# A change to a kernel

A Trainium2 kernel in raw Bass. Each change is traced through the code before it is run; then its result is given, and at the end why.

## The inputs

From the reference program:

~~~python
D_MODEL = 2048
BATCH = 1
SEQ = 256
DEPTH = 1
HY_WIDTH = D_MODEL // 2
HY_ORDER = 2
FILT_EMB = 33
FILT_BANDS = (FILT_EMB - 1) // 2
FILT_HIDDEN = 64
MIN_DECAY = math.log(1e-2) / 1.5
MAX_DECAY = math.log(1e-2) / 0.3
SG_CHUNK = 128
SG_GROUPS = 8
SG_WIDTH = D_MODEL // 2
SG_HEAD_DIM = SG_WIDTH // SG_GROUPS
N_HY_COLS = 3 * HY_WIDTH
N_SG_COLS = 2 * SG_WIDTH
N_GATE_COLS = 2 * D_MODEL
N_IN = N_HY_COLS + N_SG_COLS + N_GATE_COLS
N_EXPERT_GROUPS = 4
EXPERTS_PER_GROUP = 4
N_EXPERTS = N_EXPERT_GROUPS * EXPERTS_PER_GROUP
TOP_K_INNER = 2
D_EXPERT = D_MODEL // 4
EPS = 1e-6
kernel_name = 'hybrid_hyena_sgu_hmoe_encoder'
~~~

The reference program's inputs, by name, type and shape:

~~~text
x: float32 [1, 256, 2048]
g_mix: float32 [1, 2048]
w_in: float32 [1, 2048, 9216]
b_in: float32 [1, 9216]
conv_w: float32 [1, 3, 3072]
conv_b: float32 [1, 3072]
filt_w1: float32 [1, 33, 64]
filt_b1: float32 [1, 64]
filt_w2: float32 [1, 64, 64]
filt_b2: float32 [1, 64]
filt_w3: float32 [1, 64, 4096]
filt_freq: float32 [1, 64]
hy_skip: float32 [1, 2, 1024]
sg_ln_g: float32 [1, 1024]
sg_ln_b: float32 [1, 1024]
sg_w: float32 [1, 8, 128, 128]
sg_b: float32 [1, 8, 128]
w_hy_out: float32 [1, 1024, 2048]
w_sg_out: float32 [1, 1024, 2048]
w_out: float32 [1, 2048, 2048]
g_ffn: float32 [1, 2048]
w_rg: float32 [1, 2048, 4]
b_rg: float32 [1, 4]
w_re: float32 [1, 4, 2048, 4]
b_re: float32 [1, 4, 4]
w_gate: float32 [1, 16, 2048, 512]
w_up: float32 [1, 16, 2048, 512]
w_down: float32 [1, 16, 512, 2048]
g_final: float32 [2048]
~~~

## The kernel

This version passes the check below. Parts that the changes do not touch are left out, as marked.

~~~python
import math
from contextlib import ExitStack
import concourse.bass as bass
from concourse import mybir
F32 = mybir.dt.float32
F32R = mybir.dt.float32r
I32 = mybir.dt.int32
ACT = mybir.ActivationFunctionType
ALU = mybir.AluOpType
AX = mybir.AxisListType.X
P = 128
L = 256
TB = L // P
D = 2048
KD = D // P
W = D // 2
CT = W // P
N = 512
HALVES = W // N
C_U = 3 * W
C_GHY = 5 * W
C_GSG = 7 * W
EMB, HID = 33, 64
GROUPS, PER = 4, 4
# ... lines 25 to 30 stand in the diff
PI_HI = 6.28125
PI_LO = 2.0 * math.pi - PI_HI
GATHER_AT, GATHER_BANK = [81, 84, 87, 90], [3, 0, 1, 3]
GATE_AT = [0] + [16 + 24 * e for e in range(PER - 1)]
DOWN_AT = [32 + 24 * e for e in range(PER - 1)] + [88]
A8, B8, C8, D8, E8, M8 = 0, 4, 10, 16, 22, 26
def static_le(value, bound):
    return isinstance(value, int) and value <= bound
def build(nc, x, w_in, w_hy_out, w_sg_out, w_out, w_gate, w_up, w_down, b_in, filt_w3, hy_skip,
          ln_g, ln_b, g_ffn, g_final, b_router,
          g_mix_c, conv_w_c, conv_b_c, b_hy_c, filt_w1, filt_w2, filt_vec, sg_w_t, sg_b_t, w_router,
          zpos, decay, dft, idft, ident_in, before_in, ones_in, slots_in, rank_in, out):
    ctx = ExitStack()
    with ctx:
        def sb(name, shape, dt=F32):
            return ctx.enter_context(nc.sbuf_tensor(name, shape, dt))
        def sem(name):
            return ctx.enter_context(nc.semaphore(name))
# ... lines 49 to 63 left out
        ident = sb("ident", [P, P])
        before = sb("before", [P, P])
        ones = sb("ones", [P, P])
        slots = sb("slots", [P, CAP])
        rank = sb("rank", [P, TB, 4])
        bias = sb("bias", [P, 2, N])
        conv_w = sb("conv_w", [P, 3 * CT, 3])
        conv_b = sb("conv_b", [P, 3 * CT])
        b_hy = sb("b_hy", [P, 3 * CT])
        g_mix = sb("g_mix", [P, KD])
        fvec = sb("fvec", [P, 4])
        sgb = sb("sgb", [P, CT])
        wr = sb("wr", [P, KD, 20])
        brt = sb("brt", [P, TB, 20])
        stat = sb("stat", [P, 64])
        var = sb("var", [P, 4, TB])
        rstd = sb("rstd", [P, 4, TB])
        minus_half = sb("minus_half", [P, TB])
        (x_tok,), (prod_y, k_resp), (zt, zpad), (x2_tok,) = region(
            "region_x", TB * D,
            [("x_tok", [P, TB, D], F32)],
            [("prod_y", [P, 4, N], F32), ("k_resp", [P, 4, N], F32)],
            [("zt", [P, TB, N], F32), ("zpad", [P, 4, L + 2], F32)],
            [("x2_tok", [P, TB, D], F32)])
# ... lines 88 to 96 left out
        sil, prod, perm, perm_t, _, y_hi, y_lo, act_hi, act_lo = moe
        (dft_f, dft_i, dec, w3s, hp_skip), (lng, lnb, sgw), filt_mem, (gl_row,) = region(
# ... lines 99 to 102 left out
            [("filt_a", [P, L], F32), ("filt_b", [P, L], F32), ("filt_c", [P, L], F32), ("w1s", [EMB, HID], F32),
             ("w2s", [HID, P], F32), ("zp", [EMB, L], F32)],
            [("gl_row", [P, D], F32)])
        filt_a, filt_b, filt_c, w1s, w2s, zp = filt_mem
        vt = z_all[:, 0]
        a2 = sb("a2", [P, 2, L])
        sig = sb("sig", [P, TB, N])
        oh = sb("oh", [P, 12, TB, 4])
        posi = sb("posi", [P, 9, TB])
        comb = sb("comb", [P, TB, 4])
        combg = sb("combg", [P, 4])
        lesel = sb("lesel", [P, TB, 16])
        logits = sb("logits", [P, TB, 20])
        rounds = sb("rounds", [P, 1], I32)
# ... lines 117 to 122 stand in the diff
            "conv_done", "dve_order", "f_arg", "f_mm", "f_sin", "filt_in", "filt_mm", "ga_hi", "ga_lo", "ga_mm",
            "gelu_done", "gf_in", "gl_in", "h3_in_0", "h3_in_1", "h_ev_act", "h_ev_dve", "h_ready", "h_tr",
            "h_norm", "half_in", "hsd_ready", "inv_mm", "k_mm", "k_ready", "ln_done", "m_hi", "m_lo", "m_t", "merged_ready",
# ... lines 126 to 133 stand in the diff
                self.eng, self.s, self.base, self.k = eng, s, 0, 0
            def link(self, ins):
                ins.then_inc(self.s, 1)
                self.k += 1
                self.eng.wait_ge(self.s, self.base + self.k)
            def enter(self, base):
                self.base, self.k = base, 0
        feat_hi_k = feat_hi[:].rearrange("p (k t) -> p k t", k=KD)
        feat_lo_k = feat_lo[:].rearrange("p (k t) -> p k t", k=KD)
# ... lines 143 to 146 left out
        xg_hi = mid_hi[:].rearrange("p (k s) -> p k s", k=KD)
        xg_lo = mid_lo[:].rearrange("p (k s) -> p k s", k=KD)
        wide_t = wide[:].rearrange("p (b d) -> p b d", b=TB)
        vt_c = vt.rearrange("p (c t) -> p c t", c=CT)
        z_flat = z_all[:].rearrange("p r n -> p (r n)")
        def pair(c):
            return bank[:, 2 * (c % 2):2 * (c % 2) + 2, :]
        block = ctx.enter_context(nc.Block())
        @block.sync
        def _(sp):
            def load(idx8, u, src):
                n = 8 * idx8 + u - RAW + 1
                if not static_le(n, 0):
                    sp.wait_ge(lo_done, n)
                sp.dma_start(raw[:, u % RAW], src).then_inc(ld[u % RAW], 16)
# ... lines 162 to 169 stand in the diff
                if c >= 2:
                    sp.wait_ge(S["biased"], c - 1)
                bias_chunk(c % 2, C_U + c * N)
                for u in range(8):
                    load(A8 + c, u, win[u, :, :, C_U + c * N:C_U + (c + 1) * N])
# ... lines 175 to 177 left out
            with sp.Fori(2, 6) as c:
                for u in range(8):
                    load(B8 + c, u, win[u, :, :, bass.ds((c - 2) * N, N)])
            def gate_turns(p8, col, proj, biased):
                with sp.Fori(1, 3) as o:
                    for h in range(2):
                        sp.wait_ge(S["biased"], 2 * o + (biased + h - 3))
                        at = sp.snap((2 * o + h) * N)
# ... lines 186 to 192 left out
            sp.wait_ge(S["ot_ready"], 5)
            for b in range(TB):
                sp.dma_start(x2_tok[:, b], x[0, b * P:(b + 1) * P]).then_inc(S["x_again"], 16)
# ... lines 196 to 198 left out
            def expert(i8, pos, e, kinds):
                for kind in kinds:
                    if kind in "gu":
                        w = (w_gate if kind == "g" else w_up)[0]
                        for u in range(8):
                            src = w[bass.ds(e, 1), u * UK * P:(u + 1) * UK * P, :].rearrange(
# ... lines 205 to 207 left out
                    else:
                        for c in range(4):
                            for u in range(2):
                                src = w_down[0][bass.ds(e, 1), u * UK * P:(u + 1) * UK * P,
# ... lines 212 to 223 left out
            sp.wait_ge(S["route_ready"], 1)
# ... lines 225 to 228 left out
            for b in range(TB):
                sp.wait_ge(S["y_out"], b + 1)
                sp.dma_start(out[0, b * P:(b + 1) * P], wide_t[:, b]).then_inc(S["out_done"], 16)
            sp.wait_ge(S["out_done"], 16 * TB)
        @block.gpsimd
        def _(pool):
            pool.memset(minus_half[:], -0.5).then_inc(S["half_in"], 1)
            pool.wait_ge(S["half_in"], 1)
            for n in range(4):
                pool.wait_ge(S["var_ready"], n + 1)
                pool.tensor_tensor(rstd[:, n], var[:, n], minus_half[:], ALU.pow).then_inc(S["rstd_ready"], 1)
        @block.scalar
        def _(act):
            order = Order(act, S["act_order"])
            def split_hi(i8, u, nxt=None):
                act.wait_ge(ld[u % RAW], 16 * (i8 + u // RAW) + 16)
                n = 8 * i8 + u - SPLIT + 1
                if not static_le(n, 0):
                    act.wait_ge(unit_done, n)
                nc.scalar.activation(w_hi[:, u % SPLIT], raw[:, u % RAW], ACT.Copy).then_inc(hi_done, 1)
            def splits(i8, lo_, hi_, hooks={}):
                for u in range(lo_, hi_):
# ... lines 251 to 281 stand in the diff
                                     ACT.Gelu).then_inc(S["gelu_done"], 1)
# ... lines 283 to 295 stand in the diff
                    ins = nc.scalar.activation(zpad[:, j, 1:L + 1], bank[:, 4 + j // 2, (j % 2) * L:(j % 2 + 1) * L],
                                               ACT.Identity, bias=b_hy[:, bass.ds(4 * c + j, 1)])
                ins.then_inc(S["zpad_ready"], 1)
            def mix_evac_hi():
                act.wait_ge(S["ysg_t"], 1)
                for q in range(4):
                    nc.scalar.activation(mid_hi[:, q * N:(q + 1) * N], bank[:, 4 + q], ACT.Copy).then_inc(S["ysg_hi"], 1)
            def ln_load():
                act.wait_ge(S["a2_ready"], 1)
                act.dma_start(lng[:], ln_g.partition_broadcast(P)).then_inc(S["sg_in"], 16)
                act.dma_start(lnb[:], ln_b.partition_broadcast(P)).then_inc(S["sg_in"], 16)
                act.dma_start(sgw[:], sg_w_t).then_inc(S["sg_in"], 16)
            def table_load():
# ... lines 309 to 316 stand in the diff
                for p in range(2):
                    splits(B8 + 2 * h + p, 4, 12, {6: [lambda: z_bias(2 * h + p - 1)],
                                                   11: [lambda: z_evac(2 * h + p, p)]})
            z_bias(5)
            def h3_load(o, h):
                w3v = filt_w3[0].rearrange("h (d o n) -> d h o n", d=2, o=2)
                for d in range(2):
                    act.dma_start(w3s[d * HID:(d + 1) * HID, :],
# ... lines 325 to 328 left out
            def v_evac(o):
                for q in range(4):
                    act.wait_ge(S["v_t"], 4 * o + q + 1)
                    c, b = 4 * (q // 2), q % 2
                    nc.scalar.activation(v_tok[:, b, c * P:(c + 4) * P], bank[:, 4 + q], ACT.Copy
                                         ).then_inc(S["vtok_ready"], 1)
            def k_evac(s):
                act.wait_ge(S["k_mm"], s + 1)
                for q in range(2):
                    ins = nc.scalar.activation(k_resp[:, 2 * q:2 * q + 2], bank[:, 4 + 2 * q:6 + 2 * q], ACT.Copy)
                ins.then_inc(S["k_ready"], 1)
            def sigmoid(n):
                act.wait_ge(S["biased"], n + 5)
                nc.scalar.activation(sig[:], sig[:], ACT.Sigmoid).then_inc(S["sig_ready"], 1)
# ... lines 343 to 357 left out
            nc.scalar.activation(yhy_hi[:], vt, ACT.Copy).then_inc(S["yhy_hi_s"], 1)
            def m_evac(n, dst):
                act.wait_ge(S["m_t"], n + 1)
                for q in range(2):
                    ins = nc.scalar.activation(dst[:, q * N:(q + 1) * N], bank[:, 4 + q], ACT.Copy)
                ins.then_inc(S["m_hi"], 1)
# ... lines 364 to 368 left out
            act.wait_ge(S["yhy_lo_s"], 1)
            act.dma_start(gf_row[:], g_ffn.partition_broadcast(P)).then_inc(S["gf_in"], 16)
            act.wait_ge(S["h3_in_0"], 192)
            act.dma_start(gl_row[:], g_final.partition_broadcast(P)).then_inc(S["gl_in"], 16)
            m_evac(2, feat_hi[:, 2 * N:4 * N])
            def square(c):
                act.wait_ge(S["x_mid"], c + 1)
                for b in range(TB):
                    nc.scalar.activation(sig[:, b], x2_tok[:, b, c * N:(c + 1) * N], ACT.Square,
                                         accum_out=stat[:, 48 + 4 * b + c:49 + 4 * b + c]).then_inc(S["sumsq2"], 1)
            def h_evac(c):
                act.wait_ge(S["h_tr"], c + 1)
                nc.scalar.activation(h_t[:, 4 * c:4 * c + 2].rearrange("p k t -> p (k t)"), bank[:, 4],
                                     ACT.Copy).then_inc(S["h_ev_act"], 1)
# ... lines 383 to 387 left out
            square(3)
            h_evac(3)
            act.wait_ge(S["rstd_ready"], 3)
            act.wait_ge(S["h_tr"], 4)
# ... lines 392 to 397 stand in the diff
            nc.scalar.activation(oh[:, 1], oh[:, 0], ACT.Exp).then_inc(S["r_exp"], 1)
            act.wait_ge(S["r_m12"], 1)
            nc.scalar.activation(stat[:, 16:18], stat[:, 14:16], ACT.Exp).then_inc(S["r_exp2"], 1)
            def gather_evac(n, q, src):
                act.wait_ge(S["ga_mm"], 4 * n + q + 1)
# ... lines 403 to 415 stand in the diff
                    act.wait_ge(unit_done, 8 * i8 + (90 + 2 * q))
                    y_evac(q)
                def perm_evac():
                    act.wait_ge(S["perm_tr"], i + 1)
                    act.wait_ge(S["sc_mm"], 8 * i + 8)
                    nc.scalar.activation(perm_t[:], bank[:, 3, 0:L], ACT.Copy).then_inc(S["perm_t_s"], 1)
                def silu(e):
# ... lines 423 to 425 left out
                    else:
                        act.wait_ge(S["ga_lo"], 4 * i + 4)
                    nc.scalar.activation(sil[:], bank[:, 0], ACT.Silu).then_inc(S["silu_done"], 1)
                def act_split_hi(e):
# ... lines 430 to 432 left out
                    nc.scalar.activation(act_hi[:, e % 2], bank[:, 2], ACT.Copy).then_inc(S["act_hi_s"], 1)
# ... lines 434 to 449 left out
            y_evac(2)
            y_evac(3)
            act.wait_ge(S["moe_done"], 1)
            for b in range(TB):
                nc.scalar.activation(wide_t[:, b], x2_tok[:, b], ACT.Square,
                                     accum_out=stat[:, 20 + b:21 + b]).then_inc(S["sumsq3"], 1)
        @block.vector
        def _(dve):
# ... lines 458 to 460 left out
            def splits(i8, lo_, hi_, hooks={}):
                for u in range(lo_, hi_):
                    dve.wait_ge(hi_done, 8 * i8 + u + 1)
                    V.tensor_tensor(w_lo[:, u % SPLIT], raw[:, u % RAW], w_hi[:, u % SPLIT],
                                    ALU.subtract).then_inc(lo_done, 1)
                    for f in hooks.get(u, ()):
# ... lines 467 to 480 stand in the diff
                                     ALU.add, ALU.mult))
                link(V.tensor_scalar(filt_c[0:h], filt_b[0:h], 1.0 / (2.0 * math.pi), MAGIC, ALU.mult, ALU.add))
                link(V.tensor_scalar(filt_c[0:h], filt_c[0:h], MAGIC, None, ALU.subtract))
# ... lines 484 to 498 stand in the diff
                dve.wait_ge(S["gelu_done"], 4)
                for b in range(TB):
                    for s in range(2):
                        link(V.bn_stats(oh_flat[:, 6 * s:6 * s + 6], wide_t[:, b, W + s * N:W + (s + 1) * N]))
                    link(V.bn_aggr(stat[:, 8 + 2 * b:10 + 2 * b], oh_flat[:, 0:12]))
                V.tensor_scalar(var[:, 1], moments[:, :, 1], EPS, None, ALU.add).then_inc(S["var_ready"], 1)
            def layer_norm(b):
                dve.wait_ge(S["sg_in"], 48)
                dve.wait_ge(S["rstd_ready"], 2)
                v = wide_t[:, b, W:2 * W]
                link(V.tensor_scalar(v, v, moments[:, b, 0:1], rstd[:, 1, b:b + 1], ALU.subtract, ALU.mult))
                link(V.tensor_tensor(v, v, lng[:], ALU.mult))
                V.tensor_tensor(v, v, lnb[:], ALU.add).then_inc(S["ln_done"], 1)
            oh_flat = oh[:].rearrange("p a b c -> p (a b c)")
            def mix():
                dve.wait_ge(S["mix_done"], 1)
                for g in range(8):
                    V.scalar_tensor_tensor(wide_t[:, :, g * P:(g + 1) * P],
                                           bank[:, 4 + g // 2, (g % 2) * L:(g % 2 + 1) * L].rearrange(
                                               "p (b k) -> p b k", b=TB),
                                           sgb[:, g:g + 1], wide_t[:, :, g * P:(g + 1) * P],
                                           ALU.add, ALU.mult).then_inc(S["ysg"], 1)
            def mix_evac_lo():
                for q in range(4):
                    dve.wait_ge(S["ysg_hi"], q + 1)
                    V.tensor_tensor(mid_lo[:, q * N:(q + 1) * N], bank[:, 4 + q], mid_hi[:, q * N:(q + 1) * N],
# ... lines 525 to 530 stand in the diff
                for tap in range(3):
                    for j in range(4):
                        z = zpad[:, j, tap:tap + L]
                        if tap == 0:
                            ins = V.tensor_scalar(dst[:, j], z, w[:, j, 0:1], cb[:, j:j + 1], ALU.mult, ALU.add)
                        else:
                            ins = V.scalar_tensor_tensor(dst[:, j], z, w[:, j, tap:tap + 1], dst[:, j],
                                                         ALU.mult, ALU.add)
# ... lines 539 to 549 stand in the diff
                order.enter(k0 + 4 * (h - 1))
                for p in range(2):
                    splits(B8 + 2 * h + p, 4, 12, {6: [lambda: conv(2 * h + p - 1)]})
                assert order.k == 4
            order.enter(k0 + 8)
# ... lines 555 to 558 left out
            def h_evac(s, o, h):
                dve.wait_ge(S["filt_mm"], s + 1)
                dve.wait_ge(S[f"h3_in_{h}"], 64 * o + 64)
                link(V.tensor_tensor(prod_y[:, 0:2], bank[:, 4:6], dec[:], ALU.mult))
                link(V.tensor_tensor(prod_y[0:1, 0], prod_y[0:1, 0], hp_skip[:], ALU.add))
                V.tensor_tensor(prod_y[:, 2:4], bank[:, 6:8], dec[:], ALU.mult).then_inc(S["hsd_ready"], 1)
            def products(s):
                dve.wait_ge(S["u_mm"], s + 1)
# ... lines 567 to 569 left out
                link(V.tensor_tensor(prod_y[:, 0:2], uc, kc, ALU.mult))
                link(V.tensor_tensor(sig[:], us, ks, ALU.mult))
                link(V.tensor_tensor(prod_y[:, 0:2], prod_y[:, 0:2], sig[:], ALU.subtract))
                link(V.tensor_tensor(prod_y[:, 2:4], uc, ks, ALU.mult))
                link(V.tensor_tensor(sig[:], us, kc, ALU.mult))
                V.tensor_tensor(prod_y[:, 2:4], prod_y[:, 2:4], sig[:], ALU.add).then_inc(S["y_ready"], 1)
                dve.wait_ge(S["y_ready"], s + 1)
            def ot(s, o, h):
                dve.wait_ge(S["inv_mm"], s + 1)
                dst = z_flat[:, h * 4 * L:(h + 1) * 4 * L]
                src = bank[:, 4:6].rearrange("p b n -> p (b n)")
                V.tensor_tensor(dst, src, z_flat[:, bass.ds(o * CT * L + (CT + 4 * h) * L, 4 * L)],
                                ALU.mult).then_inc(S["ot_ready"], 1)
# ... lines 583 to 589 stand in the diff
                dst = wide_t[:, :, bass.ds(chunk * N, N)]
                if add:
                    link(V.tensor_tensor(sig[:], bank[:, 2:4], sig[:], ALU.mult))
                    V.tensor_tensor(dst, dst, sig[:], ALU.add).then_inc(S["merged_ready"], 1)
                else:
                    V.tensor_tensor(dst, bank[:, 2:4], sig[:], ALU.mult).then_inc(S["merged_ready"], 1)
            def gate_done(i8, u):
                dve.wait_ge(unit_done, 8 * i8 + u)
            def turn(i8, n0, t0, o, add, extra):
# ... lines 599 to 602 left out
                def p0():
                    gate_done(i8, 12)
                    merge(n0, 2 * o, add)
# ... lines 606 to 618 left out
            k0 = order.base + order.k
# ... lines 620 to 631 left out
            dve.wait_ge(S["yhy_hi_s"], 1)
            V.tensor_tensor(yhy_lo[:], vt, yhy_hi[:], ALU.subtract).then_inc(S["yhy_lo_s"], 1)
            def m_evac(n, hi, lo):
                dve.wait_ge(S["m_hi"], n + 1)
                for q in range(2):
                    ins = V.tensor_tensor(lo[:, q * N:(q + 1) * N], bank[:, 4 + q], hi[:, q * N:(q + 1) * N],
                                          ALU.subtract)
                ins.then_inc(S["m_lo"], 1)
# ... lines 640 to 643 left out
            def residual(c):
# ... lines 645 to 649 left out
                dst = x2_tok[:, :, cols]
                V.tensor_tensor(dst, bank[:, 2 * (c % 2):2 * (c % 2) + 2], dst, ALU.add).then_inc(S["x_mid"], 1)
                dve.wait_ge(S["x_mid"], c + 1)
                for b in range(TB):
                    ins = V.tensor_tensor(wide_t[:, b, cols], x2_tok[:, b, cols], gf_row[:, cols], ALU.mult)
# ... lines 655 to 672 left out
            for b in range(TB):
                ins = V.scalar_tensor_tensor(logits[:, b], bank[:, 6 + b, 0:20], rstd[:, 2, b:b + 1], brt[:, b],
# ... lines 675 to 688 left out
            def make_perm(i):
                pv = posi[:, bass.ds(i, 1), :].rearrange("p i b -> p (i b)")
                for b in range(TB):
                    ins = V.tensor_scalar(perm[:, b], slots[:], pv[:, b:b + 1], None, ALU.is_equal)
                ins.then_inc(S["perm_ready"], 1)
# ... lines 694 to 731 left out
            link(V.tensor_tensor(comb[:], comb[:], oh[:, 7], ALU.add))
            dve.sem_inc(S["route_ready"], 1)
            def gather_evac(n, q, src):
                dve.wait_ge(S["ga_hi"], 4 * n + q + 1)
                V.tensor_tensor(mid_lo[:, q * N:(q + 1) * N], bank[:, src], mid_hi[:, q * N:(q + 1) * N],
                                ALU.subtract).then_inc(S["ga_lo"], 1)
            def y_evac(n, q):
                dve.wait_ge(S["yg_hi"], 4 * n + q + 1)
                V.tensor_tensor(y_lo[:, q * N:(q + 1) * N], bank[:, 4 + q], y_hi[:, q * N:(q + 1) * N],
                                ALU.subtract).then_inc(S["yg_lo"], 1)
            def scatter_add(n, s, src):
                dve.wait_ge(S["sc_mm"], 8 * n + s + 1)
                dst = x2_tok[:, s % 2, (s // 2) * N:(s // 2 + 1) * N]
                V.tensor_tensor(dst, bank[:, src], dst, ALU.add).then_inc(S["sc_add"], 1)
            def combg_copy(n):
                dve.wait_ge(S["comb_mm"], n + 1)
# ... lines 748 to 758 stand in the diff
                    dve.wait_ge(unit_done, 8 * i8 + GATE_AT[e] + 16)
                    if e:
                        dve.wait_ge(S["act_t"], PER * i + e)
                    else:
                        dve.wait_ge(S["combg_s"], i + 1)
                    V.scalar_tensor_tensor(prod[:], bank[:, 1], combg[:, e:e + 1], sil[:],
                                           ALU.mult, ALU.mult).then_inc(S["prod_done"], 1)
                def act_split_lo(e):
                    dve.wait_ge(S["act_hi_s"], PER * i + e + 1)
                    V.tensor_tensor(act_lo[:, e % 2], bank[:, 2], act_hi[:, e % 2],
                                    ALU.subtract).then_inc(S["act_lo_s"], 1)
# ... lines 770 to 772 left out
                hooks = {1: [lambda: y_evac(i, 2)], 3: [lambda: y_evac(i, 3)], 60: [next_perm],
                         84: [lambda: combg_copy(i + 1)], 93: [lambda: y_evac(i + 1, 0)], 95: [lambda: y_evac(i + 1, 1)]}
# ... lines 775 to 800 left out
            dve.wait_ge(S["rstd_ready"], 4)
            for b in range(TB):
                V.scalar_tensor_tensor(wide_t[:, b], x2_tok[:, b], rstd[:, 3, b:b + 1], gl_row[:],
                                       ALU.mult, ALU.mult).then_inc(S["y_out"], 1)
        @block.tensor
        def _(pe):
            mm = nc.tensor.matmul
            def gemm(i8, u0, n, lhs, acc, hooks={}, rows=TB, start=True, stop=True, k0=0, kend=None):
                hi, lo = lhs
                for u in range(n):
                    pe.wait_ge(lo_done, 8 * i8 + u0 + u + 1)
                    s = (u0 + u) % SPLIT
                    for j in range(UK):
                        k = k0 + UK * u + j
                        first, last_k = start and u == 0 and j == 0, stop and u == n - 1 and j == UK - 1
                        for b in range(rows):
                            cols = slice(b * P, (b + 1) * P)
                            mm(acc[b], hi[:, k, cols], w_hi[:, s, j], start=first, stop=False)
                            mm(acc[b], hi[:, k, cols], w_lo[:, s, j], start=False, stop=False)
                            last = mm(acc[b], lo[:, k, cols], w_hi[:, s, j], start=False, stop=last_k)
                    last.then_inc(unit_done, 1)
                    for f in hooks.get(u0 + u, ()):
                        f()
                return last
            def acc(p):
                return [bank[:, 2 * p], bank[:, 2 * p + 1]]
# ... lines 827 to 852 stand in the diff
                pe.wait_ge(S["zpad_ready"], 1)
                pe.wait_ge(S["f_arg"], 2)
                for g in range(8):
                    last = mm(bank[:, 4 + g // 2, (g % 2) * L:(g % 2 + 1) * L].rearrange("p (b k) -> p b k", b=TB),
                              sgw[:, g], wide_t[:, :, W + g * P:W + (g + 1) * P], start=True, stop=True)
                last.then_inc(S["mix_done"], 1)
            def sgu_transpose():
                pe.wait_ge(S["ysg"], 8)
                for k in range(CT):
                    for b in range(TB):
                        last = nc.tensor.transpose(bank[:, 4 + k // 2, (k % 2) * L + b * P:(k % 2) * L + (b + 1) * P],
                                                   wide_t[:, b, k * P:(k + 1) * P], ident[:])
                last.then_inc(S["ysg_t"], 1)
            def z_transpose(c):
                pe.wait_ge(S["zt_ready"], c + 1)
                if isinstance(c, int) and c == 0:
                    pe.wait_ge(S["f_arg"], 2)
                else:
                    pe.wait_ge(S["zpad_ready"], c)
                    pe.wait_ge(S["ysg_lo"], 4)
                for j in range(4):
                    for b in range(TB):
                        last = nc.tensor.transpose(bank[:, 4 + j // 2, (j % 2) * L + b * P:(j % 2) * L + (b + 1) * P],
                                                   zt[:, b, j * P:(j + 1) * P], ident[:])
                last.then_inc(S["z_t"], 1)
            pe.wait_ge(S["biased"], 3)
            gemm(B8, 0, 8, feat, acc(0), {})
            pe.wait_ge(S["biased"], 4)
            gemm(B8 + 1, 0, 8, feat, acc(1), {1: [lambda: z_transpose(0)], 4: [sgu_mix]})
            sgu_transpose()
            with pe.Fori(1, 3) as h:
                for p in range(2):
                    pe.wait_ge(S["zt_ready"], 2 * h + p - 1)
                    gemm(B8 + 2 * h + p, 0, 8, feat, acc(p), {2: [lambda: z_transpose(2 * h + p - 1)]})
            z_transpose(5)
            def v_transpose(o):
                pe.wait_ge(S["ot_ready"], 2 * o + 1)
                for q in range(4):
                    c, b = 4 * (q // 2), q % 2
                    for j in range(4):
                        last = nc.tensor.transpose(bank[:, 4 + q, j * P:(j + 1) * P],
                                                   vt_c[:, c + j, b * P:(b + 1) * P], ident[:])
                    last.then_inc(S["v_t"], 1)
            def filt(s, o, h):
                pe.wait_ge(S["h3_in_%d" % h], 64 * o + 64)
                if h == 0:
                    pe.wait_ge(S["vtok_ready"], 4 * o + 4)
                else:
                    pe.wait_ge(S["ot_ready"], 2 * o + 2)
                for d in range(2):
                    for b in range(TB):
                        last = mm(bank[:, 4 + 2 * d + b], a2[:, d, b * P:(b + 1) * P], w3s[:], start=True, stop=True)
                last.then_inc(S["filt_mm"], 1)
            def transform(rhs_c, rhs_s):
                for f in range(4):
                    rhs = rhs_c if f < 2 else rhs_s
                    for b in range(TB):
                        last = mm(bank[:, 4 + f], dft_f[:, b, f * P:(f + 1) * P], rhs[b], start=b == 0, stop=b == TB - 1)
# ... lines 911 to 915 left out
            def spectrum(s, h):
                pe.wait_ge(S["k_ready"], s + 1)
                v = [v_tok[:, b, h * N:(h + 1) * N] for b in range(TB)]
                transform(v, v).then_inc(S["u_mm"], 1)
            def inverse(s):
                pe.wait_ge(S["y_ready"], s + 1)
                for j in range(4):
                    for f in range(4):
                        last = mm(bank[:, 4 + j // 2, (j % 2) * L:(j % 2 + 1) * L], prod_y[:, f, j * P:(j + 1) * P],
                                  dft_i[:, f], start=f == 0, stop=f == 3)
                last.then_inc(S["inv_mm"], 1)
            def turn(i8, n0, o, proj, hooks):
                pe.wait_ge(S["biased"], n0 + 4)
# ... lines 929 to 931 left out
                pe.wait_ge(S["biased"], n0 + 5)
# ... lines 933 to 935 left out
            pe.wait_ge(S["zt_ready"], 6)
            pe.wait_ge(S["ysg_lo"], 4)
# ... lines 938 to 948 left out
            def m_transpose(n, chunk):
                pe.wait_ge(S["yhy_lo_s"], 1)
                if not static_le(n, 0):
                    pe.wait_ge(S["m_lo"], n)
                for j in range(4):
                    for b in range(TB):
                        last = nc.tensor.transpose(bank[:, 4 + j // 2, (j % 2) * L + b * P:(j % 2) * L + (b + 1) * P],
                                                   wide_t[:, b, chunk * N + j * P:chunk * N + (j + 1) * P], ident[:])
                last.then_inc(S["m_t"], 1)
# ... lines 958 to 963 left out
            def h_transpose(c):
# ... lines 965 to 968 left out
                for j in range(4):
                    for b in range(TB):
                        k = 4 * c + j
                        last = nc.tensor.transpose(bank[:, 4 + j // 2, (j % 2) * L + b * P:(j % 2) * L + (b + 1) * P],
# ... lines 973 to 978 stand in the diff
                    for k in range(4 * c, 4 * c + 4):
                        last = mm(bank[:, 6 + b, 0:20], h_t[:, k, b * P:(b + 1) * P], wr[:, k],
                                  start=k == 0, stop=k == KD - 1)
                return last
# ... lines 983 to 991 left out
            for c in range(4):
                if c >= 2:
                    pe.wait_ge(S["x_mid"], c - 1)
# ... lines 995 to 1002 left out
            router(3).then_inc(S["r_mm"], 1)
# ... lines 1004 to 1008 left out
            mm(bank[:, 2, 64:68], ones[:], oh[:, 2, 1], start=False, stop=True).then_inc(S["pos_mm"], 1)
            def gather(n, q, dst):
                for kk in range(4):
                    k = 4 * q + kk
                    for b in range(TB):
                        last = mm(bank[:, dst, kk * CAP:(kk + 1) * CAP], wide_t[:, b, k * P:(k + 1) * P], perm[:, b],
                                  start=b == 0, stop=b == TB - 1)
                last.then_inc(S["ga_mm"], 1)
            def comb_gather(n):
                pe.wait_ge(S["perm_ready"], n + 1)
                for b in range(TB):
                    last = mm(bank[:, 2, 0:4], perm[:, b], comb[:, b], start=b == 0, stop=b == TB - 1)
                last.then_inc(S["comb_mm"], 1)
# ... lines 1022 to 1032 left out
            def group(i8, i):
# ... lines 1034 to 1041 left out
                def act_transpose(e):
# ... lines 1043 to 1049 left out
                    for k in range(4):
                        last = nc.tensor.transpose(bank[:, 2, k * P:(k + 1) * P], prod[:, k * P:(k + 1) * P], ident[:])
# ... lines 1052 to 1065 left out
                def perm_transpose():
                    pe.wait_ge(S["sc_add"], 8 * i + 8)
                    for b in range(TB):
                        last = nc.tensor.transpose(bank[:, 3, b * P:(b + 1) * P], perm[:, b], ident[:])
# ... lines 1070 to 1130 left out
def kernel(**inputs):
# ... lines 1132 to 1141 left out
    laid.update(
        ln_g=a["sg_ln_g"], ln_b=a["sg_ln_b"], g_ffn=a["g_ffn"], g_final=a["g_final"][None],
        b_router=np.tile(np.concatenate([a["b_rg"][0], a["b_re"][0].reshape(-1)])[None], (1, TB)).reshape(1, TB, 20),
        g_mix_c=cols(a["g_mix"][0]),
        conv_w_c=np.stack([cols(a["conv_w"][0, j], vfirst) for j in range(3)], axis=-1),
        conv_b_c=cols(a["conv_b"][0], vfirst),
        b_hy_c=cols(a["b_in"][0, :3 * W], vfirst),
        filt_w1=a["filt_w1"],
        filt_w2=np.concatenate([a["filt_w2"][0]] * 2, axis=1),
        filt_vec=np.stack([np.tile(a["filt_freq"][0], 2), np.tile(a["filt_b1"][0], 2), np.tile(a["filt_b2"][0], 2),
                           np.repeat(np.array([1.0, -1.0], np.float32), HID)], axis=1),
        sg_w_t=a["sg_w"][0].transpose(2, 0, 1),
        sg_b_t=a["sg_b"][0].T,
        w_router=np.concatenate([a["w_rg"][0], a["w_re"][0].transpose(1, 0, 2).reshape(D, -1)], axis=1)
# ... lines 1156 to 1167 left out
~~~

## The check

Each version is built for the chip and then run in the instruction-level simulator with its race detector on. The run must end, and the outputs must be finite and agree with the reference within bounds. A version can fail by a data race, a semaphore race, a deadlock, NaN or inf, wrong values, a read of memory that it has not written, or a refusal by the build. The simulator fills memory that was never written with NaN and refuses most reads of bytes that still belong to an earlier tile.

## Change 1, to the kernel above

~~~diff
--- before.py
+++ after.py
@@ -25,6 +25,7 @@
 FE = D // 4
 CAP = 128
 EPS = 1e-6
+CONSTS = 10
 UK = 2
 RAW, SPLIT = 8, 4
 MAGIC = 1.5 * 2.0 ** 23
@@ -117,6 +118,7 @@
         bank = ctx.enter_context(nc.psum_tensor("bank", [P, 8, N], F32))
         ld = [sem(f"weights_loaded_{i}") for i in range(RAW)]
         hi_done, lo_done, unit_done = sem("hi_done"), sem("lo_done"), sem("unit_done")
+        x_in = [sem(f"x_in_{c}") for c in range(D // N)]
         bias_in = [sem("bias_in_0"), sem("bias_in_1")]
         S = {n: sem(n) for n in (
             "a2_ready", "act_hi_s", "act_lo_s", "act_order", "act_t", "biased", "comb_mm", "combg_s", "consts_in",
@@ -126,8 +128,8 @@
             "mix_done", "moe_done", "oh_ready", "ot_ready", "out_done", "perm_ready", "perm_t_s",
             "perm_tr", "pos_mm", "prod_done", "r_exp", "r_exp2", "r_log", "r_m12", "r_mm", "route_ready",
             "rstd_ready", "sc_add", "sc_mm", "sg_in", "sig_ready", "silu_done", "sumsq", "sumsq2", "sumsq3",
-            "tables_in", "u_mm", "v_t", "var_ready", "vtok_ready", "x_again", "x_in", "x_mid", "xr", "xr_hi",
-            "xr_lo", "xr_t", "y_out", "y_ready", "yg_hi", "yg_lo", "yhy_hi_s", "yhy_lo_s", "ysg", "ysg_hi", "ysg_lo",
+            "ident_ready", "g_mix_in", "tables_in", "u_mm", "v_t", "var_ready", "vtok_ready", "x_again", "x_mid", "x_hi",
+            "x_lo", "x_t", "y_out", "y_ready", "yg_hi", "yg_lo", "yhy_hi_s", "yhy_lo_s", "ysg", "ysg_hi", "ysg_lo",
             "ysg_t", "z_t", "zpad_ready", "zt_ready")}
         class Order:
             def __init__(self, eng, s):
@@ -162,8 +164,9 @@
             def rows(w):
                 return w.rearrange("(u j p) n -> u p j n", j=UK, p=P)
             win, why, wsg, wo = rows(w_in[0]), rows(w_hy_out[0]), rows(w_sg_out[0]), rows(w_out[0])
-            for b in range(TB):
-                sp.dma_start(x_tok[:, b], x[0, b * P:(b + 1) * P]).then_inc(S["x_in"], 16)
+            for c in range(D // N):
+                sp.dma_start(x_tok[:, :, c * N:(c + 1) * N],
+                             x[0].rearrange("(b p) d -> p b d", p=P)[:, :, c * N:(c + 1) * N]).then_inc(x_in[c], 16)
             def bias_chunk(k, col):
                 sp.dma_start(bias[:, k], b_in[0:1, bass.ds(col, N)].partition_broadcast(P)).then_inc(bias_in[k], 16)
             for c in range(4):
@@ -251,31 +254,26 @@
                     split_hi(i8, u)
                     for f in hooks.get(u, ()):
                         f()
-            for dst, src in ((ident, ident_in), (g_mix, g_mix_c), (conv_w, conv_w_c), (conv_b, conv_b_c),
-                             (b_hy, b_hy_c), (fvec, filt_vec), (before, before_in), (ones, ones_in),
-                             (slots, slots_in), (rank, rank_in), (sgb, sg_b_t), (wr, w_router)):
-                act.dma_start(dst[:], src).then_inc(S["consts_in"], 16)
-            n_const = 12
-            act.dma_start(brt[:], b_router.partition_broadcast(P)).then_inc(S["consts_in"], 16)
-            n_const += 1
-            for dst, src in ((w1s, filt_w1[0]), (w2s, filt_w2), (zp, zpos)):
-                act.dma_start(dst[:], src).then_inc(S["filt_in"], 16)
-            act.wait_ge(S["x_in"], 16 * TB)
-            for b in range(TB):
-                nc.scalar.activation(wide_t[:, b], x_tok[:, b], ACT.Square,
-                                     accum_out=stat[:, b:b + 1]).then_inc(S["sumsq"], 1)
-            act.wait_ge(S["rstd_ready"], 1)
-            for b in range(TB):
-                nc.scalar.activation(wide_t[:, b], x_tok[:, b], ACT.Copy,
-                                     scale=rstd[:, 0, b:b + 1]).then_inc(S["xr"], 1)
-            act.wait_ge(S["consts_in"], 16 * n_const)
-            for q in range(KD // 2):
-                act.wait_ge(S["xr_t"], q + 1)
+            act.dma_start(ident[:], ident_in).then_inc(S["ident_ready"], 16)
+            act.dma_start(g_mix[:], g_mix_c).then_inc(S["g_mix_in"], 16)
+            def filter_load():
+                for dst, src in ((fvec, filt_vec), (w1s, filt_w1[0]), (w2s, filt_w2), (zp, zpos)):
+                    act.dma_start(dst[:], src).then_inc(S["filt_in"], 16)
+            def consts_load():
+                for dst, src in ((conv_w, conv_w_c), (conv_b, conv_b_c), (b_hy, b_hy_c), (sgb, sg_b_t),
+                                 (before, before_in), (ones, ones_in), (slots, slots_in), (rank, rank_in),
+                                 (wr, w_router), (brt, b_router.partition_broadcast(P))):
+                    act.dma_start(dst[:], src).then_inc(S["consts_in"], 16)
+            def x_evac(q):
+                act.wait_ge(S["x_t"], q + 1)
                 for j in range(2):
                     k = 2 * q + j
                     ins = nc.scalar.activation(feat_hi_k[:, k], bank[:, 4 + q % 4, j * L:(j + 1) * L], ACT.Copy,
                                                scale=g_mix[:, k:k + 1])
-                    ins.then_inc(S["xr_hi"], 1)
+                    ins.then_inc(S["x_hi"], 1)
+            def x_square(b):
+                nc.scalar.activation(wide_t[:, b], x_tok[:, b], ACT.Square,
+                                     accum_out=stat[:, b:b + 1]).then_inc(S["sumsq"], 1)
             def gelu(c):
                 act.wait_ge(S["biased"], c + 1)
                 nc.scalar.activation(wide_t[:, 0:2, bass.ds(c * N, N)], wide_t[:, 0:2, bass.ds(c * N, N)],
@@ -283,13 +281,14 @@
             def filter_sine(n, dst):
                 act.wait_ge(S["f_arg"], n)
                 nc.scalar.activation(dst, filt_c[0:HID if n == 1 else P], ACT.Sin).then_inc(S["f_sin"], 1)
-            filter_sine(1, filt_a[0:HID])
-            filter_sine(2, a2[:, 0])
             def z_evac(c, parity):
                 act.wait_ge(unit_done, 8 * (B8 + c) + 8)
-                nc.scalar.activation(zt[:], pair(parity), ACT.Copy).then_inc(S["zt_ready"], 1)
+                for b in range(TB):
+                    ins = nc.scalar.activation(zt[:, b], pair(parity)[:, b], ACT.Copy, scale=rstd[:, 0, b:b + 1])
+                ins.then_inc(S["zt_ready"], 1)
             def z_bias(c):
                 act.wait_ge(S["z_t"], c + 1)
+                act.wait_ge(S["consts_in"], 16 * CONSTS)
                 if not static_le(c, 0):
                     act.wait_ge(S["conv_done"], c)
                 for j in range(4):
@@ -309,8 +308,13 @@
                 act.wait_ge(S["mix_done"], 1)
                 act.dma_start(dft_f[:], dft).then_inc(S["tables_in"], 16)
                 act.dma_start(dft_i[:], idft).then_inc(S["tables_in"], 16)
+            act.wait_ge(S["g_mix_in"], 16)
+            x_evac(0)
             splits(A8, 0, 52, {
-                7: [ln_load], 12: [lambda: gelu(0)], 20: [lambda: gelu(1)], 28: [lambda: gelu(2)],
+                **{u: [lambda u=u: x_evac(u + 1)] for u in range(7)},
+                7: [filter_load, lambda: x_square(0)], 8: [lambda: x_square(1)], 9: [consts_load],
+                12: [lambda: gelu(0)], 14: [lambda: filter_sine(1, filt_a[0:HID])],
+                18: [lambda: filter_sine(2, a2[:, 0])], 22: [ln_load], 20: [lambda: gelu(1)], 28: [lambda: gelu(2)],
                 36: [lambda: gelu(3)], 43: [lambda: z_evac(0, 0)], 45: [lambda: z_bias(0)],
                 49: [table_load], 51: [lambda: z_evac(1, 1), mix_evac_hi]})
             with act.Fori(1, 3) as h:
@@ -392,6 +396,7 @@
             for b in range(TB):
                 nc.scalar.activation(wide_t[:, b], wide_t[:, b], ACT.Copy,
                                      scale=rstd[:, 2, b:b + 1]).then_inc(S["h_norm"], 1)
+            act.wait_ge(S["r_mm"], 1)
             nc.scalar.activation(perm_t[:, 0:P], ident[:], ACT.Copy, scale=0.0)
             nc.scalar.activation(perm_t[:, P:2 * P], ident[:], ACT.Copy, scale=0.0).then_inc(S["perm_t_s"], 1)
             act.wait_ge(S["r_log"], 1)
@@ -403,13 +408,14 @@
                 nc.scalar.activation(mid_hi[:, q * N:(q + 1) * N], bank[:, src], ACT.Copy).then_inc(S["ga_hi"], 1)
             def y_evac(q):
                 nc.scalar.activation(y_hi[:, q * N:(q + 1) * N], bank[:, 4 + q], ACT.Copy).then_inc(S["yg_hi"], 1)
+            for q in range(2):
+                nc.scalar.activation(y_hi[:, q * N:(q + 1) * N], x2_tok[:, 0, q * N:(q + 1) * N], ACT.Copy
+                                     ).then_inc(S["yg_hi"], 1)
             for q in range(4):
                 gather_evac(0, q, 4 + q)
-            act.wait_ge(S["ga_lo"], 4)
-            y_evac(0)
-            y_evac(1)
             def group(i8, i):
                 def y_evac_last(q):
+                    act.wait_ge(S["ga_lo"], 4 * i + 4)
                     act.wait_ge(unit_done, 8 * i8 + (2 * q - 6))
                     y_evac(q)
                 def y_evac_here(q):
@@ -467,14 +473,15 @@
                         f()
             def mean_square(n, src):
                 V.tensor_scalar(var[:, n], src, 1.0 / D, EPS, ALU.mult, ALU.add).then_inc(S["var_ready"], 1)
-            dve.wait_ge(S["sumsq"], TB)
-            mean_square(0, stat[:, 0:2])
-            for q in range(KD // 2):
+            def x_evac(q):
+                dve.wait_ge(S["x_hi"], 2 * q + 2)
                 for j in range(2):
                     k = 2 * q + j
-                    dve.wait_ge(S["xr_hi"], 2 * q + 2)
                     V.scalar_tensor_tensor(feat_lo_k[:, k], bank[:, 4 + q % 4, j * L:(j + 1) * L], g_mix[:, k:k + 1],
-                                           feat_hi_k[:, k], ALU.mult, ALU.subtract).then_inc(S["xr_lo"], 1)
+                                           feat_hi_k[:, k], ALU.mult, ALU.subtract).then_inc(S["x_lo"], 1)
+            def x_norm():
+                dve.wait_ge(S["sumsq"], TB)
+                mean_square(0, stat[:, 0:2])
             def filter_arg(n, h, bcol):
                 dve.wait_ge(S["f_mm"], n)
                 link(V.tensor_scalar(filt_b[0:h], bank[0:h, 4, 0:L], fvec[0:h, bcol:bcol + 1], fvec[0:h, 0:1],
@@ -484,15 +491,16 @@
                 link(V.scalar_tensor_tensor(filt_b[0:h], filt_c[0:h], -PI_HI, filt_b[0:h], ALU.mult, ALU.add))
                 link(V.scalar_tensor_tensor(filt_b[0:h], filt_c[0:h], -PI_LO, filt_b[0:h], ALU.mult, ALU.add))
                 V.tensor_scalar(filt_c[0:h], filt_b[0:h], math.pi, -math.pi, ALU.min, ALU.max).then_inc(S["f_arg"], 1)
-            filter_arg(1, HID, 1)
-            filter_arg(2, P, 2)
-            dve.wait_ge(S["f_sin"], 2)
-            V.tensor_scalar(a2[:, 1], a2[:, 0], fvec[:, 3:4], None, ALU.mult).then_inc(S["a2_ready"], 1)
+            def filter_sign():
+                dve.wait_ge(S["f_sin"], 2)
+                V.tensor_scalar(a2[:, 1], a2[:, 0], fvec[:, 3:4], None, ALU.mult).then_inc(S["a2_ready"], 1)
             def sg_add(c, par):
                 dve.wait_ge(unit_done, 8 * (A8 + c) + 8)
                 dve.wait_ge(bias_in[par], 16 * (c // 2 + 1))
+                dve.wait_ge(S["rstd_ready"], 1)
                 for b in range(TB):
-                    ins = V.tensor_tensor(wide_t[:, b, c * N:(c + 1) * N], pair(par)[:, b], bias[:, par], ALU.add)
+                    ins = V.scalar_tensor_tensor(wide_t[:, b, c * N:(c + 1) * N], pair(par)[:, b],
+                                                 rstd[:, 0, b:b + 1], bias[:, par], ALU.mult, ALU.add)
                 ins.then_inc(S["biased"], 1)
             moments = stat[:, 8:12].rearrange("p (b m) -> p b m", m=2)
             def ln_moments():
@@ -525,6 +533,7 @@
                                     ALU.subtract).then_inc(S["ysg_lo"], 1)
             def conv(c):
                 dve.wait_ge(S["zpad_ready"], c + 1)
+                dve.wait_ge(S["consts_in"], 16 * CONSTS)
                 dst = z_flat[:, bass.ds(c * 4 * L, 4 * L)].rearrange("p (j t) -> p j t", j=4)
                 w = conv_w[:, bass.ds(4 * c, 4), :]
                 cb = conv_b[:, bass.ds(4 * c, 4)]
@@ -539,11 +548,18 @@
                     if tap < 2:
                         link(ins)
                 ins.then_inc(S["conv_done"], 1)
-            link(V.memset(zpad[:, :, 0:1], 0.0))
-            link(V.memset(zpad[:, :, L + 1:L + 2], 0.0))
+            def pad_borders():
+                link(V.memset(zpad[:, :, 0:1], 0.0))
+                link(V.memset(zpad[:, :, L + 1:L + 2], 0.0))
             hooks = {8 * c + 11: [lambda c=c: sg_add(c, c % 2)] for c in range(4)}
-            hooks.update({37: [ln_moments], 39: [lambda: layer_norm(0)], 41: [lambda: layer_norm(1)],
+            hooks.update({32: [pad_borders], 37: [ln_moments], 39: [lambda: layer_norm(0)], 41: [lambda: layer_norm(1)],
                           45: [lambda: conv(0)], 47: [mix], 51: [mix_evac_lo]})
+            hooks.update({u: [lambda u=u: x_evac(u + 1)] for u in range(7)})
+            hooks[9] = [x_norm]
+            hooks[14] = [lambda: filter_arg(1, HID, 1)]
+            hooks[18] = [lambda: filter_arg(2, P, 2)]
+            hooks[20] = [filter_sign]
+            x_evac(0)
             splits(A8, 0, 52, hooks)
             k0 = order.base + order.k
             with dve.Fori(1, 3) as h:
@@ -583,7 +599,8 @@
             def gate_add(n, par, turn):
                 dve.wait_ge(bias_in[par], 16 * (turn + 3))
                 for b in range(TB):
-                    ins = V.tensor_tensor(sig[:, b], bank[:, b], bias[:, par], ALU.add)
+                    ins = V.scalar_tensor_tensor(sig[:, b], bank[:, b], rstd[:, 0, b:b + 1], bias[:, par],
+                                                 ALU.mult, ALU.add)
                 ins.then_inc(S["biased"], 1)
             def merge(n, chunk, add):
                 dve.wait_ge(S["sig_ready"], n + 1)
@@ -748,11 +765,12 @@
                 if not static_le(n, 0):
                     dve.wait_ge(S["prod_done"], PER * n)
                 V.tensor_copy(combg[:], bank[:, 2, 0:4]).then_inc(S["combg_s"], 1)
+            dve.wait_ge(S["r_mm"], 1)
+            for q in range(2):
+                V.tensor_copy(y_lo[:, q * N:(q + 1) * N], x2_tok[:, 0, q * N:(q + 1) * N]).then_inc(S["yg_lo"], 1)
             for q in range(4):
                 gather_evac(0, q, 4 + q)
             combg_copy(0)
-            y_evac(0, 0)
-            y_evac(0, 1)
             def group(i8, i):
                 def product(e):
                     dve.wait_ge(S["silu_done"], PER * i + e + 1)
@@ -827,26 +845,33 @@
             feat = (feat_hi_k, feat_lo_k)
             mid = (mid_hi_k, mid_lo_k)
             yhy = (yhy_hi_k, yhy_lo_k)
-            n_const = 13
-            pe.wait_ge(S["consts_in"], 16 * n_const)
-            pe.wait_ge(S["xr"], TB)
-            for q in range(KD // 2):
+            def x_transpose(q):
+                if q % 2 == 0:
+                    pe.wait_ge(x_in[q // 2], 16)
                 if q >= 4:
-                    pe.wait_ge(S["xr_lo"], 2 * (q - 4) + 2)
+                    pe.wait_ge(S["x_lo"], 2 * (q - 4) + 2)
                 for j in range(2):
                     for b in range(TB):
                         k = 2 * q + j
                         last = nc.tensor.transpose(bank[:, 4 + q % 4, j * L + b * P:j * L + (b + 1) * P],
-                                                   wide_t[:, b, k * P:(k + 1) * P], ident[:])
-                last.then_inc(S["xr_t"], 1)
-            pe.wait_ge(S["xr_lo"], KD)
-            pe.wait_ge(S["filt_in"], 48)
-            mm(bank[0:HID, 4, 0:L], w1s[:], zp[:], start=True, stop=True).then_inc(S["f_mm"], 1)
-            pe.wait_ge(S["f_sin"], 1)
-            mm(bank[:, 4, 0:L], w2s[:], filt_a[0:HID], start=True, stop=True).then_inc(S["f_mm"], 1)
-            for c in range(4):
-                if c >= 2:
-                    pe.wait_ge(S["biased"], c - 1)
+                                                   x_tok[:, b, k * P:(k + 1) * P], ident[:])
+                last.then_inc(S["x_t"], 1)
+            def filter_first():
+                pe.wait_ge(S["filt_in"], 64)
+                mm(bank[0:HID, 4, 0:L], w1s[:], zp[:], start=True, stop=True).then_inc(S["f_mm"], 1)
+            def filter_second():
+                pe.wait_ge(S["f_sin"], 1)
+                mm(bank[:, 4, 0:L], w2s[:], filt_a[0:HID], start=True, stop=True).then_inc(S["f_mm"], 1)
+            pe.wait_ge(S["ident_ready"], 16)
+            for q in range(4):
+                x_transpose(q)
+            for u in range(8):
+                pe.wait_ge(S["x_lo"], 2 * u + 2)
+                gemm(A8, u, 1, feat, acc(0), {u: [lambda: x_transpose(u + 4)] if u < 4 else []},
+                     start=u == 0, stop=u == 7, k0=UK * u)
+            gemm(A8 + 1, 0, 8, feat, acc(1), {2: [filter_first], 6: [filter_second]})
+            for c in range(2, 4):
+                pe.wait_ge(S["biased"], c - 1)
                 gemm(A8 + c, 0, 8, feat, acc(c % 2))
             def sgu_mix():
                 pe.wait_ge(S["ln_done"], TB)
@@ -973,6 +998,7 @@
                                                    wide_t[:, b, k * P:(k + 1) * P], ident[:])
                 last.then_inc(S["h_tr"], 1)
             def router(c):
+                pe.wait_ge(S["consts_in"], 16 * CONSTS)
                 pe.wait_ge(S["h_ev_act"], c + 1)
                 pe.wait_ge(S["h_ev_dve"], c + 1)
                 for b in range(TB):
~~~

### Trace

1. The hunks, in order.
- `CONSTS = 10` is added.
- The semaphores `x_in[0..3]`, `ident_ready`, `g_mix_in`, `x_hi`, `x_lo` and `x_t` replace `x_in` and the `xr` family.
- Sync loads `x_tok` by column chunk instead of by token block.
- Scalar start: constants are split over four semaphores, `x_evac` and `x_square` become hooks, and the `xr` normalisation is gone. The filter sines move into hooks.
- `z_evac` scales by `rstd[:, 0]`, and `z_bias` waits for `consts_in`.
- Scalar routing tail: an `r_mm` wait comes before `perm_t`, the first two `y_hi` quarters come from `x2_tok`, and `y_evac_last` gains a `ga_lo` wait.
- Vector: `x_evac`, `x_norm`, the filter steps and `pad_borders` become hooks. `sg_add` and `gate_add` multiply by `rstd`, `conv` waits for constants, and `y_lo` is seeded from `x2_tok`.
- Tensor: `x_tok` is transposed directly and interleaved with units 0 to 7, the filter matmuls are hooks of A8+1, and `router` waits for constants.

2. Arithmetic. Normalisation by token commutes with the projection, since g_mix acts on the contraction index. After the projection, tokens lie on partitions, so `rstd[:, 0, b:b + 1]` is the right per-partition scalar. Is any projection left unscaled? `sg_add` gives acc*rstd+bias, and `gate_add` does the same. `z_evac` scales before the transpose and `z_bias` adds `b_hy` afterwards. The three kinds of input column are covered, and the bias is never scaled.

3. Input loading. `x[0].rearrange("(b p) d -> p b d")` puts token b*128+p at partition p, block b, as before. Each `x_in[c]` has one DMA, so 16 means landed. Chunk c covers k = 4c..4c+3, which are q = 2c and 2c+1. `if q % 2 == 0: pe.wait_ge(x_in[q // 2], 16)` covers both.

4. Transposes and PSUM, q = 0, 4, 7.
- q=0 writes bank 4, `x_t` becomes 1, Scalar evacuates k=0,1 and `x_hi` becomes 2. Vector waits for 2 and `x_lo` becomes 2.
- q=4 reuses bank 4 and waits `x_lo` >= 2.
- q=7 reuses bank 7 and waits `x_lo` >= 8, which is the end of q=3.
- The Scalar and Vector reads of one bank are separated by `dve.wait_ge(S["x_hi"], 2 * q + 2)`. The PSUM collision warning in the Trainium skill on the partial sum buffer is met. The open accumulation sits in banks 0 and 1, so transposes in banks 4 to 7 do not touch its bits.

5. One-unit `gemm` calls. For u=0, `start` is true and k=0,1. For u=3, k0=6, s=3, it waits `lo_done` 4, and neither start nor stop is set. For u=7, k=14,15 and `stop` is true. Hook key `u` equals u0+0, so `x_transpose(u + 4)` fires for u<4. Features are guarded by `x_lo` >= 2u+2.

6. Can the interleave lock? Scalar runs x_evac(0), split 0, x_evac(1), and so on. At hook 3 it needs `x_t` 5, given after unit 0. Unit 0 needs `lo_done` 1 and `x_lo` 2, both from before Vector's hook 0. At hook 6 Scalar needs `x_t` 8, given after unit 3, which needs `lo_done` 4 and `x_lo` 8. Split 6 itself needs only `unit_done` 3. It proceeds.

7. Filter and statistics.
- Squares at Scalar hooks 7 and 8 feed Vector hook 9, then `var_ready`, Pool, and `rstd_ready` 1. Vector needs that at hook 11.
- `filter_first` runs after unit 10. Vector hook 14 gives `f_arg` 1, Scalar hook 14 gives `f_sin` 1, and Tensor after unit 14 gives `f_mm` 2. Hooks 18 follow, then Vector hook 20 gives `a2_ready`, and Scalar hook 22 loads the layer-norm tables.
- Unit 14 needs `lo_done` 15, given by split 14 before the Vector hook blocks. Sync's wait for `biased` 1 comes before chunk 2 only, and unit 11 is in chunk 1.
- No cycle forms.

8. Dictionary overwrites? Vector keys are 0..6, 9, 11, 14, 18, 19, 20, 27, 32, 35, 37, 39, 41, 45, 47 and 51. They are distinct. Scalar's literal keys are distinct too, 20 following 22 being only textual order.

9. Bank 4 around the filter. The first filter matmul follows the `x_lo` 16 wait of u=7. The second waits `f_sin` 1, which follows `f_arg` 1 and so Vector's read of bank 4. `z_transpose(0)` keeps its `f_arg` 2 wait.

10. Constants.
- `consts_load` has conv_w, conv_b, b_hy, sgb, before, ones, slots, rank, wr and brt. That is ten, 160 in total.
- `filter_load` has four, and Tensor waits for 64. Vector reads `fvec` after `f_mm`, hence after that wait.
- `mix` at 47 reads `sgb` after `conv(0)` at 45 waited for 160.
- Vector reads `g_mix` after `x_hi`, which follows Scalar's `g_mix_in` wait.
- Scalar's own late `ident` read follows `x_t`, which follows `ident_ready`.

11. Removed waits. Does Scalar read `rstd[:, 0]` unordered in `z_evac`? `gelu` waits for `biased`, and Vector raised that after `rstd_ready` 1. Does `x_square` read `x_tok` before it lands? `x_evac(7)` waited for `x_t` 8, after all four `x_in` waits. Its scratch write to `wide_t` precedes `sg_add` through `sumsq`.

12. Reuse of region_x. `pad_borders` at Vector hook 32 writes `zpad` over `x_tok`. The Tensor reads precede `x_t`, `x_hi` and Vector's wait. The Scalar squares precede `sumsq` 2. `zt` is written at hook 43, after the same readers. The borders and `z_bias` columns 1..L are disjoint. In the other region, `ln_load` waits for `a2_ready`, after every filter reader.

13. Link counting. Moving linked instructions keeps their total, and `k0` is formed after `splits(A8, 0, 52, hooks)`. Each loop trip still makes 2*2 = 4 links, so the assert holds.

14. Routing tail.
- `yg_hi` and `yg_lo` still get two increments each before group 0, so later thresholds match. The seeds are finite `x2_tok`, multiplied by a zero `perm_t`.
- Does `yg_lo` still imply `yg_hi`? Not for the seeds directly. Scalar writes both `y_hi` quarters before `ga_hi` 1, and Vector's `ga_lo` waits for `ga_hi`, so any reader after `ga_lo` is ordered. Tensor's scatter waits are in left-out lines, but its group matmuls consume `mid_lo`.
- Reuse of the moe region is partly unprinted. Both engines wait `r_mm` 1, after the last router read of `h_t`.
- `y_evac_last` waits for `ga_lo` 4i+4. That is 4 at i=0, already produced by the four initial gathers, and it keeps Scalar off banks 6 and 7 while Vector reads them.

15. Operand rules. Each new `scalar_tensor_tensor` has one PSUM tensor, one SBUF tensor and a [P,1] scalar. The Trainium skill on the Vector engine's PSUM reads allows one PSUM tensor input. The Scalar scale pointers are [P,1] as well. Pool touches no PSUM.

16. Weighing. No fault is met on the printed lines. The riskiest new access is the seed of `y_hi` and `y_lo` in shared memory, closed by the `r_mm` waits and the `ga_hi` to `ga_lo` chain, with some aliases and scatter waits unprinted. Next is the interleaved start, closed by `pe.wait_ge(S["x_lo"], 2 * u + 2)`. The forecast is a pass.

Verdict before the run: it passes the check (chance of passing: 85 in 100).

### Result

The version passed the check.

## Why change 1 passed

A near version failed with a data race:

~~~text
PsumBankConflict: PSUM bank conflict (core 0): Activation READ(bank) and the earlier DVE READ(bank) both use PSUM bank 6, partitions 0-31, and nothing orders them: the earlier instruction is DVE instruction #489 and engine Activation is only synchronized with DVE instructions through #472.
Prior Instruction I-5441 : DVE TensorTensor wait:S[ga_hi]>=3 out=[dt.float32r@mid_lo_set+1024:[[2048, 128], [1, 512]]] in=[dt.float32@bank_set+3072:[[4096, 128], [1, 512]], dt.float32r@mid_hi_set+1024:[[2048, 128], [1, 512]]] op=AluOpType.subtract  update:S[ga_lo]++1
[cut]
~~~

From that version to this one:

~~~diff
--- before.py
+++ after.py
@@ -26,4 +26,5 @@
 CAP = 128
 EPS = 1e-6
+CONSTS = 10
 UK = 2
 RAW, SPLIT = 8, 4
@@ -288,4 +289,5 @@
             def z_bias(c):
                 act.wait_ge(S["z_t"], c + 1)
+                act.wait_ge(S["consts_in"], 16 * CONSTS)
                 if not static_le(c, 0):
                     act.wait_ge(S["conv_done"], c)
@@ -414,4 +416,5 @@
             def group(i8, i):
                 def y_evac_last(q):
+                    act.wait_ge(S["ga_lo"], 4 * i + 4)
                     act.wait_ge(unit_done, 8 * i8 + (2 * q - 6))
                     y_evac(q)
@@ -531,4 +534,5 @@
             def conv(c):
                 dve.wait_ge(S["zpad_ready"], c + 1)
+                dve.wait_ge(S["consts_in"], 16 * CONSTS)
                 dst = z_flat[:, bass.ds(c * 4 * L, 4 * L)].rearrange("p (j t) -> p j t", j=4)
                 w = conv_w[:, bass.ds(4 * c, 4), :]
@@ -995,4 +999,5 @@
                 last.then_inc(S["h_tr"], 1)
             def router(c):
+                pe.wait_ge(S["consts_in"], 16 * CONSTS)
                 pe.wait_ge(S["h_ev_act"], c + 1)
                 pe.wait_ge(S["h_ev_dve"], c + 1)
~~~

The easiest place to break was the group entry. The change removes `act.wait_ge(S["ga_lo"], 4)` together with the first two `y_evac` calls. That wait had kept Scalar's following PSUM reads behind Vector's initial gather subtractions. The change puts `act.wait_ge(S["ga_lo"], 4 * i + 4)` inside `y_evac_last`, which demands 4 at i=0.

The near version lacks that line. Its message names a Vector TensorTensor waiting `S[ga_hi]>=3`, reading `bank_set+3072` and writing `mid_lo_set+1024`. With 512 elements per bank this is bank 6, q=2: Vector's `gather_evac(0, 2, 6)`. The Activation read is not printed. It is likely `y_evac(2)`, which reads `bank[:, 4 + q]`, since that is the Scalar read of bank 6 that the added wait guards. The remaining wait there is `unit_done` at `8 * i8 + (2 * q - 6)`. It counts Tensor units, and the message shows that it left Scalar synchronized with Vector only through #472, before #489.

The deciding rule is in the message and in the Trainium skill on PSUM collisions: two engines on one bank and quadrant must be ordered, reads against reads included. The other lines added between the versions concern `consts_in`, and the message does not involve them.

On a chip. No chip run of this version is shown, and a pass in the simulator leaves that open.

The trace in hindsight. The forecast was right. Step 14 decided it: it found the new `ga_lo` wait and said that it "keeps Scalar off banks 6 and 7 while Vector reads them". One phrase there is false: "already produced by the four initial gathers". Nothing makes the four increments complete when Scalar arrives; the near version's run shows Vector's q=2 subtraction unordered with it, so the wait must really hold.

Step 16 ranked the `y_hi` and `y_lo` seeds as riskiest, above this wait. Step 14's scatter ordering and region reuse rested partly on left-out lines; the result settles them for the simulator only. The recounts in steps 4 to 10 hold: `x_lo` 8 for q=7, `x_t` 8 at hook 6, `lo_done` 15 for unit 14, ten constant loads giving 160.

To carry over. When a change removes an early PSUM evacuation along with its semaphore wait, list every later read by that engine that the wait also ordered against another engine, and check that each bank is guarded again, even when both accesses are reads.
